# A change to a kernel

A Trainium2 kernel in raw Bass. Each change is traced through the code before it is run; then its result is given, and at the end why.

## The inputs

From the reference program:

~~~python
D_MODEL = 2048
BATCH = 1
SEQ = 256
DEPTH = 2
DEC_BATCH = 8
DEC_SEQ = 8
PAST_LEN = 2048
PAGE_SIZE = 128
N_MIXERS = 2
N_POOL_LAYERS = (DEPTH + 1) // 2
N_MLSTM_LAYERS = DEPTH // 2
POOL_WINDOWS = (2, 4, 8, 16)
N_POOL_GROUPS = len(POOL_WINDOWS)
POOL_GROUP_DIM = D_MODEL // N_POOL_GROUPS
POOL_BUF = max(POOL_WINDOWS) - 1
MLSTM_HEADS = 4
QK_DIM = D_MODEL // 2
V_DIM = D_MODEL
QK_HEAD_DIM = QK_DIM // MLSTM_HEADS
V_HEAD_DIM = V_DIM // MLSTM_HEADS
MLSTM_IN_DIM = 2 * QK_DIM + 2 * V_DIM + 2 * MLSTM_HEADS
CHUNK = 64
GATE_CAP = 15.0
D_FF = 4 * D_MODEL
EPS = 1e-6
kernel_name = "hybrid_pool_mlstm_decoder_step"
_drawn_inputs = setup_inputs
def setup_inputs(seed: int = 0) -> dict:
    key = jax.random.key(seed)
    ks = jax.random.split(key, 20)
    nrm = jax.random.normal
    f32 = jnp.float32
    b_i = 0.1 * nrm(ks[10], (N_MLSTM_LAYERS, MLSTM_HEADS), f32)
    b_f = jnp.linspace(3.0, 6.0, MLSTM_HEADS, dtype=f32)[None, :] + 0.1 * nrm(ks[11], (N_MLSTM_LAYERS, MLSTM_HEADS), f32)
    return {
        "x_prompt": nrm(ks[0], (BATCH, SEQ, D_MODEL), f32),
        "x_sample": nrm(ks[1], (DEC_BATCH, DEC_SEQ, D_MODEL), f32),
        "state_pool": nrm(ks[2], (N_POOL_LAYERS, DEC_BATCH, POOL_BUF, D_MODEL), f32),
        "state_mlstm_C": 0.05 * nrm(ks[3], (N_MLSTM_LAYERS, DEC_BATCH, MLSTM_HEADS, QK_HEAD_DIM, V_HEAD_DIM), f32),
        "state_mlstm_n": 0.1 * nrm(ks[4], (N_MLSTM_LAYERS, DEC_BATCH, MLSTM_HEADS, QK_HEAD_DIM), f32),
        "state_mlstm_m": nrm(ks[5], (N_MLSTM_LAYERS, DEC_BATCH, MLSTM_HEADS), f32),
        "norm_mix": 1.0 + 0.02 * nrm(ks[6], (DEPTH, D_MODEL), f32),
        "norm_ffn": 1.0 + 0.02 * nrm(ks[7], (DEPTH, D_MODEL), f32),
        "norm_final": 1.0 + 0.02 * nrm(ks[8], (D_MODEL,), f32),
        "pool_w": nrm(ks[9], (N_POOL_LAYERS, N_POOL_GROUPS, POOL_GROUP_DIM, POOL_GROUP_DIM), f32) * POOL_GROUP_DIM ** -0.5,
        "pool_scale": 1.0 + 0.02 * nrm(ks[12], (N_POOL_LAYERS, D_MODEL), f32),
        "mlstm_w_in": nrm(ks[13], (N_MLSTM_LAYERS, D_MODEL, MLSTM_IN_DIM), f32) * D_MODEL ** -0.5,
        "mlstm_b_gate": jnp.concatenate([b_i, b_f], axis=-1),
        "mlstm_head_norm": 1.0 + 0.02 * nrm(ks[14], (N_MLSTM_LAYERS, V_DIM), f32),
        "mlstm_w_out": nrm(ks[15], (N_MLSTM_LAYERS, V_DIM, D_MODEL), f32) * V_DIM ** -0.5,
        "ffn_w_up": nrm(ks[16], (DEPTH, D_MODEL, D_FF), f32) * D_MODEL ** -0.5,
        "ffn_w_down": nrm(ks[17], (DEPTH, D_FF, D_MODEL), f32) * D_FF ** -0.5,
    }
def setup_inputs(seed=0):
    import zlib
    import numpy as np
    out = dict(_drawn_inputs(seed))
    spreads = {}
    factors = {}
    for name, (base, spread) in spreads.items():
        noise = np.random.default_rng([zlib.crc32(name.encode()), seed]).standard_normal(out[name].shape)
        drawn = base * np.exp(spread * noise) if base else spread * noise
        out[name] = __import__('jax').numpy.asarray(drawn.astype(out[name].dtype))
    for name, factor in factors.items():
        out[name] = (out[name] * factor).astype(out[name].dtype)
    return out
~~~

## The kernel

This version passes the check below. Parts that the changes do not touch are left out, as marked.

~~~python
from contextlib import ExitStack
import numpy as np
import concourse.bass as bass
from concourse import mybir
F32 = mybir.dt.float32
F32R = mybir.dt.float32r
ACT = mybir.ActivationFunctionType
ALU = mybir.AluOpType
P = 128
D = 2048
KT = D // P
TP, NSEQ, TS = 256, 8, 8
NS = NSEQ * TS
T = TP + NS
TT = 3
ROWS = (P, P, NS)
EPS = 1e-6
RING = 4
# ... lines 19 to 27 left out
NEAR = PAD - TS
B0, B1, BS, BP = 0, P + 16, 2 * P + 16, 2 * P + 16 + NS
B_ALL = BP + NS
HEADS, DK, DV = 4, 256, 512
# ... lines 32 to 34 left out
GP = 32
# ... lines 36 to 39 left out
R_NEGM, R_E, R_WI, R_DEC, R_WK, R_ALL = 0, T, 2 * T, 2 * T + NS, 2 * T + NS + 16, 3 * T + NS + 16
# ... lines 41 to 70 left out
def between(h, c):
    if c == 0:
        return ("num", h, 0)
    if c == 1:
        return ("updp", h, 0)
    pieces = [("turn", h + 1, t) for t in range(TT)] + [None, ("score", h + 1, 0)]
    return pieces[c - 2] if h + 1 < HEADS and c - 2 < len(pieces) else None
def fill_list():
    out = [("cols", 0, 0)] + [("turn", 0, t) for t in range(TT)] + [("score", 0, 0)]
    for h in range(HEADS):
        for b in range(NSEQ):
            out += [between(h, b)] if between(h, b) else []
            out.append(("upd", h, b))
# ... lines 84 to 89 stand in the diff
ITEM = {it: n for n, it in enumerate(ITEMS)}
def c_slot(h, b):
    return (ITEM[h, b] + 3) % C_SLOTS
def c_loads(h, b):
    n = ITEM[h, b]
    return sum(1 for m in range(n % C_SLOTS, n + 1, C_SLOTS) if ITEMS[m][1] != "prompt")
def c_stores(h, b):
    return ITEM[h, b] // C_SLOTS + 1
# ... lines 98 to 100 left out
def bc(ap, shape):
    return ap.unsqueeze(1).broadcast_to(shape)
def build(nc, A, O):
    with ExitStack() as ctx:
# ... lines 105 to 109 left out
        def sem(name):
            return ctx.enter_context(nc.semaphore(name))
# ... lines 112 to 117 left out
        ones = one[:, 0:1].broadcast_to([P, P])
        causal = sb("causal", [P, P])
        causal_s = sb("causal_s", [P, NS])
        seqmask = sb("seqmask", [P, TT, 1 + NSEQ])
# ... lines 122 to 167 left out
        with ExitStack() as r:
            kvp = sb("kvp", [P, 2, DV + DK], F32, r)
            kvs = sb("kvs", [P, DV + DK], F32, r)
            v3 = sb("v3", [P, 2, DV], F32R, r)
            k3 = sb("k3", [P, 2, DK], F32R, r)
# ... lines 173 to 180 left out
            eb = hs[:, 0:448]
# ... lines 182 to 190 left out
            cols = sb("cols", [P, 6, HEADS], F32, r)
            dect = sb("dect", [1 + NSEQ, HEADS], F32, r)
        negm, EW, dec_row = gate_row[:, R_NEGM:R_E], gate_row[:, R_E:R_DEC], gate_row[:, R_DEC:R_WK]
# ... lines 194 to 197 left out
        c_at = [cst[:, 0], cst[:, 1], cst[:, 2], w_raw[:, RING - 1]]
# ... lines 199 to 201 left out
        X = [ctx.enter_context(nc.psum_tensor(f"X{i}", [P, 512], F32)) for i in range(4)]
        x_in = [sem(f"x_in{t}") for t in range(TT)]
# ... lines 204 to 209 left out
        c_in = [sem(f"c_in{i}") for i in range(C_SLOTS)]
        c_out = [sem(f"c_out{i}") for i in range(C_SLOTS)]
# ... lines 212 to 230 left out
        pool_c = sem("pool_chain")
# ... lines 232 to 257 left out
        filled = sem("filled")
        drained = sem("drained")
        drained_a = sem("drained_a")
        eb_exp = sem("eb_exp")
        prep_ok = sem("prep_ok")
# ... lines 263 to 265 left out
        c_hi_ok = sem("c_hi_ok")
        c_lo_ok = sem("c_lo_ok")
# ... lines 268 to 274 stand in the diff
        v3_ok = sem("v3_ok")
        k3_hi_ok = sem("k3_hi_ok")
# ... lines 277 to 279 left out
        x2_turned = sem("x2_turned")
# ... lines 281 to 302 left out
        w_gate = A["mlstm_w_in"][0].rearrange("(k p) n -> p k n", p=P)[:, :, 2 * HEADS * DK + 2 * D:]
# ... lines 304 to 309 left out
        def tok(t):
            return slice(t * P, t * P + ROWS[t])
        def half_of(h):
            return slice(NS * (h % 2), NS * (h % 2) + NS)
        def quarter_of(h, g, n):
            q = (2 * (h % 2) + g + n) % 4
            return slice(q * GP, (q + 1) * GP)
# ... lines 317 to 328 left out
        def scan(eng, link, op):
            for n in range(8):
                w, a, b = 1 << n, scan_p[n % 2], scan_p[1 - n % 2]
                link(eng.tensor_tensor(b[:, P:], a[:, P:], a[:, P - w:P + TP - w], op))
# ... lines 333 to 337 left out
        def _(sp):
            parts = (slice(0, NC), slice(NC, D))
            near = slice(NS, NS + NSEQ * NEAR)
# ... lines 341 to 344 left out
            def gain_load(i, rows, at):
                sp.dma_start(gain[rows, at], A["mix_rows"][rows, at]).then_inc(gain_in[i], 16)
            def residual_load(g):
                sp.dma_start(hT[:, MT * g:MT * g + MT, :], A["x_cols"][:, MT * g:MT * g + MT, :]).then_inc(h_in[g], 16)
            for t in range(TT):
                src = A["x_prompt"][0, t * P:(t + 1) * P, :] if t < 2 else A["x_sample"].rearrange("b t d -> (b t) d")
                sp.dma_start(xrow[0:ROWS[t], t, :], src).then_inc(x_in[t], 16)
            gain_load(0, slice(0, NS), parts[0])
# ... lines 353 to 355 left out
            gain_load(1, slice(0, NS), parts[1])
# ... lines 357 to 364 left out
            gain_load(2, slice(P - GP, P), slice(0, D))
# ... lines 366 to 368 left out
            def state_load(h, b):
                n = ITEM[h, b]
                if n >= C_SLOTS:
                    sp.wait_ge(c_out[c_slot(h, b)], 16 * (c_stores(h, b) - 1))
                elif c_slot(h, b) == C_SLOTS - 1:
                    sp.wait_ge(w_lo_ok, chunk_no(S_QKV + 7, CH - 1) + 1)
# ... lines 375 to 385 stand in the diff
                if h < HEADS:
                    sp.wait_ge(w_lo_ok, chunk_no(S_O, a) - A_RING + 1)
# ... lines 388 to 415 left out
            for h in range(HEADS):
                for c in range(CH):
                    load_o(CH * h + c + A_RING)
                    for it in going:
                        if it + C_SLOTS < len(ITEMS) and ITEMS[it + C_SLOTS][1] != "prompt":
                            state_load(*ITEMS[it + C_SLOTS])
                    going = [ITEM[h, c]]
                    if c == 1:
                        state_store(h, "prompt")
                        going.append(ITEM[h, "prompt"])
                    state_store(h, c)
            for c in range(A_RING, CH):
                if c == RING - 1:
                    sp.wait_ge(c_out[C_SLOTS - 1], 16 * len(ITEMS) // C_SLOTS)
# ... lines 430 to 437 left out
            sp.dma_start(fin_gain, A["norm_final"].rearrange("(o d) -> o d", o=1)[:, D - NC:].broadcast_to([P, NC])).then_inc(fin_in, 16)
            for n, t in enumerate(LAST_TILES):
                rows = tok(t)
                sp.wait_ge(y_done, 2 * n + 1)
                sp.dma_start(O["y_last"][rows, :], yrow[0:ROWS[t], t, D - NC:]).then_inc(y_out, 16)
                sp.wait_ge(y_done, 2 * n + 2)
                sp.dma_start(O["y_first"][:, FT * rows.start:FT * rows.stop], yrow[:, t, 0:FT * ROWS[t]]).then_inc(y_out, 16)
            for i in range(C_SLOTS):
                sp.wait_ge(c_out[i], 16 * len(ITEMS) // C_SLOTS)
# ... lines 447 to 449 left out
            sp.wait_ge(y_out, 16 * 2 * TT)
        @block.gpsimd
        def _(pool):
            n_chain = [0]
            def link(ins):
                n_chain[0] += 1
                ins.then_inc(pool_c, 1)
                pool.wait_ge(pool_c, n_chain[0])
# ... lines 458 to 493 left out
            for at in (0, NS):
                rows = slice(at, at + NS)
# ... lines 496 to 498 left out
            for n in range(4):
                rows = slice(n * GP, (n + 1) * GP)
# ... lines 501 to 515 left out
            def squares(j, base, tiles=KT):
# ... lines 517 to 519 left out
                for k in range(tiles):
# ... lines 521 to 523 left out
                    pool.tensor_tensor(acc[:, :], acc[:, :], sqt[:, :], ALU.add).then_inc(ssq_ok, 1)
                    pool.wait_ge(ssq_ok, KT * j + k + 1)
            link(pool.memset(acc[:, :], 0.0))
            for k in range(KT):
                pool.wait_ge(sq_ok, k + 1)
                pool.tensor_tensor(acc[:, :], acc[:, :], sqt[:, :], ALU.add).then_inc(ssq_ok, 1)
# ... lines 530 to 572 left out
            scan(pool, link, ALU.add)
            link(pool.tensor_copy(nbrow[:, 0:TP], scan_p[0][:, P:]))
            link(pool.tensor_copy(seqs(nbrow), scan_s[1][:, :, 4:]))
            link(pool.tensor_scalar(grow[:, :], grow[:, :], CAP, None, ALU.mult))
            link(pool.tensor_tensor(grow[:, :], grow[:, :], nbrow[:, :], ALU.add))
# ... lines 578 to 580 left out
            link(pool.tensor_copy(scan_p[0][:, P:], grow[:, 0:TP]))
            pool.tensor_copy(scan_s[0][:, :, 4:], seqs(grow)).then_inc(g_ok, 1)
            pool.wait_ge(m_ok, 2)
            m0b = m0[:, :].unsqueeze(2).broadcast_to([HEADS, NSEQ, TS])
            last_s = seqs(mrow)[:, :, TS - 1]
            last_p = mrow[:, TP - 1:TP]
# ... lines 587 to 592 left out
            link(pool.tensor_tensor(gates[:, R_WK:R_WK + TP], grow[:, 0:TP], last_p.broadcast_to([HEADS, TP]), ALU.subtract))
            link(pool.tensor_tensor(seqs(gates, R_WK), seqs(grow),
                                    last_s.unsqueeze(2).broadcast_to([HEADS, NSEQ, TS]), ALU.subtract))
            link(pool.tensor_tensor(mnew[:, 0:1], last_p, nbrow[:, TP - 1:TP], ALU.subtract))
            link(pool.tensor_tensor(mnew[:, 1:], last_s, seqs(nbrow)[:, :, TS - 1], ALU.subtract))
            link(pool.memset(cols[:, :, :], 0.0))
# ... lines 599 to 605 left out
            def rows_of(h):
# ... lines 607 to 609 left out
                pool.dma_start(gate_row[:, :], head_gates[h:h + 1, :].broadcast_to([P, R_WK])).then_inc(rows_in, 16)
            pool.wait_ge(gates_exp, 1)
            pool.dma_start(head_gates, gates[:, 0:R_WK]).then_inc(rows_out, 16)
            pool.wait_ge(rows_out, 16)
# ... lines 614 to 628 stand in the diff
                link(pool.tensor_tensor(s4, att(h), att(h), ALU.mult))
                link(pool.tensor_tensor(s4[:, 0:2], s4[:, 0:2], s4[:, 2:4], ALU.add))
                if h:
                    pool.wait_ge(x3_filled, X3_USES[f"ms{h - 1}"])
                pool.tensor_tensor(hss[:, :], s4[:, 0], s4[:, 1], ALU.add).then_inc(hss_ok, 1)
            def query(h, b):
                n, at = state_no(h, b), slice(b * TS, (b + 1) * TS)
                old = slice((b - 2) % NSEQ * TS, ((b - 2) % NSEQ + 1) * TS)
                pool.wait_ge(q2_ok, 2 * (h + 1))
                if n > 1:
# ... lines 639 to 645 stand in the diff
                    if h and b == 1:
# ... lines 647 to 654 stand in the diff
            pool.dma_start(O["n_sample"][0].rearrange("b h d -> b (h d)"), nrow[1:, :]).then_inc(outs, 16)
            pool.wait_ge(x3_filled, X3_USES["ms3"])
            pool.wait_ge(att_ok, HEADS)
# ... lines 658 to 662 left out
        def _(act):
            shift = [0] * RING
            def split(s, c):
# ... lines 666 to 672 left out
                act.activation(w_hi[:, c % RING], w_raw[:, c % RING], ACT.Copy).then_inc(w_hi_ok, 1)
            def split_o(a):
# ... lines 675 to 678 left out
                act.activation(w_hi[:, o_slot(a)], w_raw[:, o_slot(a)], ACT.Copy).then_inc(w_hi_ok, 1)
            def split_pool(n):
# ... lines 681 to 683 left out
                act.activation(w_hi[:, n % RING], w_raw[:, n % RING], ACT.Copy).then_inc(w_hi_ok, 1)
            def slab(s, after=None, mid=None, last=False):
                for i in range(CH):
# ... lines 687 to 690 left out
                    elif isinstance(s, int) and s == S_OUT and i == 0:
                        split(s, A_LEAD)
                        split(s, LEAD)
                    elif c < CH:
                        split(s, c)
                    elif not last:
# ... lines 697 to 726 left out
            def op_split(j, k, scale):
                act.activation(op_hi[:, k, :], hT[:, k, :], ACT.Copy, scale=scale).then_inc(op_hi_ok, 1)
            def d_hi(g):
                for i in range(MT):
# ... lines 731 to 733 left out
                    act.activation(a_hi[:, k, TP:T], X[i][:, TP:T], ACT.Copy).then_inc(d_hi_ok, 1)
# ... lines 735 to 774 left out
            for j in range(MT):
                s = S_QKV - MT + j
                slab(s, norm_op(s, 1, V_MIX + KT))
                if j == 0:
                    act.wait_ge(small_in, 48)
                    act.wait_ge(gw_lo_ok, 2)
                    for n, at in enumerate((GP, 64)):
                        act.activation(gw_hi[:, :, at:at + HEADS], gw_raw[:, :, n * HEADS:(n + 1) * HEADS],
                                       ACT.Copy).then_inc(gw_hi_ok, 1)
            slab(S_QKV, None, {6: lambda: root(2, Rb[:, :], rv[:, :])})
            act.wait_ge(gz_ok, 3)
            act.activation(grow[:, :], gz[:, 0, :], ACT.Tanh, scale=1.0 / CAP, bias=bgate[:, 0:1]).then_inc(tanh_ok, 1)
            act.activation(gz[:, 1, :], gz[:, 1, :], ACT.Tanh, scale=1.0 / CAP, bias=bgate[:, 1:2]).then_inc(act_c, 1)
            act.wait_ge(act_c, 1)
            act.activation(gz[:, 1, :], gz[:, 1, :], ACT.Exp, scale=-CAP).then_inc(tanh_ok, 1)
            act.wait_ge(tanh_ok, 2)
            act.activation(scan_p[0][:, P:], gz[:, 1, 0:TP], ACT.Ln, bias=1.0).then_inc(tanh_ok, 1)
            act.activation(scan_s[0][:, :, 4:], gz[:, 1, TP:].rearrange("h (b t) -> h b t", t=TS), ACT.Ln,
                           bias=1.0).then_inc(tanh_ok, 1)
# ... lines 794 to 796 left out
            act.activation(gates[:, R_E:], gates[:, R_E:], ACT.Exp).then_inc(gates_exp, 1)
            def prep(h, i):
# ... lines 799 to 813 stand in the diff
                act.wait_ge(r2_inv, h + 1)
# ... lines 815 to 821 stand in the diff
                act.activation(v3[src, g, :], kvs[src, 0:DV], ACT.Copy).then_inc(v3_hi_ok, 1)
                act.activation(v3[quarter_of(h, g, 2), g, :], kvs[src, 0:DV], ACT.Copy).then_inc(v3_hi_ok, 1)
                act.activation(k3[src, g, :], kvs[src, DV:], ACT.Copy).then_inc(k3_hi_ok, 1)
                act.activation(k3[quarter_of(h, g, 1), g, :], kvs[src, DV:], ACT.Copy).then_inc(k3_hi_ok, 1)
            def key(h, b):
                g = b // 4
                if b > 1:
                    act.wait_ge(filled, FILL["upd", h, b - 2])
                elif h:
                    act.wait_ge(filled, FILL["upd", h - 1, NSEQ - 2 + b])
                act.wait_ge(k3_ok, 2 * h + g + 1)
                act.activation(kwb[:, b % 2, :], k3[:, g, :].bitcast(F32), ACT.Copy,
                               scale=parts[:, (2 * h + g) % 4, b % 4:b % 4 + 1]).then_inc(kwb_ok, 1)
            def state_hi(n):
                h, b = n // NSEQ, n % NSEQ
                act.wait_ge(c_in[c_slot(h, b)], 16 * c_loads(h, b))
                if n == 1:
                    act.wait_ge(gemm, used(S_QKV + 7, CH - 1))
                elif n:
                    act.wait_ge(qc_done, n - 1)
                act.activation(c_hi[n % 2], c_at[c_slot(h, b)], ACT.Copy).then_inc(c_hi_ok, 1)
# ... lines 843 to 849 stand in the diff
                z4 = qkv[:, z_block(h):z_block(h) + 4, :]
                act.activation(z4, z4, ACT.Sigmoid).then_inc(ez_ok, 1)
            def att_hi(k):
                act.wait_ge(att_ok, k // 4 + 1)
                act.activation(a_hi[:, k, :], qkv[:, KT + k, :], ACT.Copy).then_inc(att_hi_ok, 1)
# ... lines 855 to 857 left out
            for h in range(HEADS):
                if h:
                    samples_kept(h - 1)
                for c in range(CH):
# ... lines 862 to 864 left out
                    elif h + 1 < HEADS:
# ... lines 866 to 874 left out
                    if c == 1:
                        act.wait_ge(filled, FILL["updp", h, 0])
# ... lines 877 to 882 stand in the diff
                    if state_no(h, c) + 1 < NSEQ * HEADS:
                        state_hi(state_no(h, c) + 1)
# ... lines 885 to 904 left out
            def sample_pairs():
                act.wait_ge(gemm, tile_done(S_END - MT - 1, MT - 1))
                for n, part in enumerate((a_hi, a_lo)):
                    act.activation(s_pair[:, :, n * NS:(n + 1) * NS], part[:, :, TP:T].bitcast(F32), ACT.Copy).then_inc(pair_ok, 1)
# ... lines 909 to 913 left out
            for n, t in enumerate(LAST_TILES):
                rows, r = slice(0, ROWS[t]), rcol[0:ROWS[t], t:t + 1]
                act.wait_ge(last_done, n + 1)
                if t == 2:
                    act.activation(s_half, G[NS:P, t, :], ACT.Copy).then_inc(half_ok, 1)
                    act.wait_ge(both_ok, 1)
                act.activation(relu[rows, 0:2, :].rearrange("p a t -> p (a t)")[:, 0:NC], s_half if t == 2 else G[rows, t, :],
                               ACT.Square, accum_out=scol[rows, t:t + 1]).then_inc(sq_end, 1)
# ... lines 922 to 924 left out
        def _(v):
            n_chain = [0]
            def link(ins):
                n_chain[0] += 1
                ins.then_inc(dve, 1)
                v.wait_ge(dve, n_chain[0])
# ... lines 931 to 961 left out
            def inverse(j, dst, src, n):
                v.tensor_scalar(dst, src, 1.0 / n, EPS, ALU.mult, ALU.add).then_inc(r_inv, 1)
                v.wait_ge(r_inv, 2 * j - 1)
                v.reciprocal(dst, dst).then_inc(r_inv, 1)
            def tile_inverse(t):
                v.wait_ge(x_sq, t + 1)
                r = rcol[0:ROWS[t], t:t + 1]
                v.tensor_scalar(r, xcol[0:ROWS[t], t:t + 1], 1.0 / D, EPS, ALU.mult, ALU.add).then_inc(r0_inv, 1)
# ... lines 970 to 1027 left out
            for g in range(GROUPS):
# ... lines 1029 to 1031 left out
                for m in range(MT):
                    k = MT * g + m
                    v.wait_ge(gemm, pool_tile(g, m))
                    v.scalar_tensor_tensor(out=hT[:, k, :], in0=G[:, m, 0:T], scalar=vec(V_SCALE + k), in1=hT[:, k, :],
                                           op0=ALU.mult, op1=ALU.add).then_inc(evicted, 1)
# ... lines 1037 to 1048 left out
            def add(k0):
                def evict(m):
                    h = hT[:, bass.ds(k0 + m, 1), :]
                    v.tensor_tensor(h, G[:, m:m + 1, 0:T], h, ALU.add).then_inc(evicted, 1)
                return evict
            def add_norm(s, j, col):
                k0 = (s % 4) * MT
                def evict(m):
                    h = hT[:, k0 + m, :]
                    v.tensor_tensor(h, G[:, m, 0:T], h, ALU.add).then_inc(evicted, 1)
# ... lines 1059 to 1063 left out
            def ffn(layer, s0, rj):
# ... lines 1065 to 1073 left out
                with v.Fori(0, MT) as j:
                    slab(s0 + 4 + j, add(j * MT))
                with v.Fori(1, SLICES - 1) as sl:
                    with v.Fori(0, MT) as j:
                        slab(s0 + sl * 8 + j, hidden(s0 + sl * 8 + j, f0 + sl * KT + j * MT))
                    with v.Fori(0, MT) as j:
                        slab(s0 + 4 + sl * 8 + j, add(j * MT))
# ... lines 1081 to 1110 left out
            v.tensor_scalar(mrow[:, 0:TP], scan_p[0][:, P:], 0.0, None, ALU.max).then_inc(m_ok, 1)
            v.tensor_tensor(seqs(mrow), scan_s[1][:, :, 4:], m0[:, :].unsqueeze(2).broadcast_to([HEADS, NSEQ, TS]),
                            ALU.max).then_inc(m_ok, 1)
            with v.Fori(0, 3) as j:
                slab(S_QKV + 4 + j, proj(lambda m: j * MT + (KT + m)))
            def token_gates():
# ... lines 1117 to 1145 stand in the diff
                                           in1=eb[half_of(h), 384:448], op0=ALU.mult, op1=ALU.mult)
                    v.tensor_copy(nts[:, :], X[1][:, 0:18]).then_inc(drained, 1)
                    v.wait_ge(dec_ok, h + 1)
                    for t in range(2):
# ... lines 1150 to 1156 stand in the diff
                                              nts[:, 9 * t + 1:9 * t + 9].unsqueeze(2).broadcast_to([P, NSEQ, TS]), ALU.mult)
                    ins.then_inc(prep_ok, 1)
            slab(S_QKV + 7, proj(lambda m: KT + 12 + m),
                 {0: token_gates, **{i + 1: (lambda i=i: prep(0, i)) for i in range(TT + 2)}})
            def mean_square(h):
                v.wait_ge(x3_filled, X3_USES[f"ms{h}"])
                v.tensor_scalar(r2b[:, :], X[3][:, 0:T], 1.0 / DV, EPS, ALU.mult, ALU.add).then_inc(x3_read, 1)
# ... lines 1164 to 1178 left out
            def samples_out(h):
                v.wait_ge(x2_turned, h + 1)
                v.tensor_tensor(att(h)[:, :, TP:T], X[2][:, 0:4 * NS].rearrange("p (a t) -> p a t", t=NS),
                                bc(rds[:, :], [P, 4, NS]), ALU.mult).then_inc(att_s, 1)
            def state_lo(n):
                h, b = n // NSEQ, n % NSEQ
                v.wait_ge(c_hi_ok, n + 1)
                v.tensor_tensor(c_lo[n % 2], c_at[c_slot(h, b)], c_hi[n % 2].bitcast(F32), ALU.subtract).then_inc(c_lo_ok, 1)
            def group_lo(h, g):
                src = quarter_of(h, g, 0)
                v.wait_ge(v3_hi_ok, 2 * (2 * h + g + 1))
                v.tensor_tensor(v3[quarter_of(h, g, 1), g, :], kvs[src, 0:DV], v3[src, g, :].bitcast(F32),
                                ALU.subtract).then_inc(v3_ok, 1)
                v.wait_ge(k3_hi_ok, 2 * (2 * h + g + 1))
                v.tensor_tensor(k3[quarter_of(h, g, 2), g, :], kvs[src, DV:], k3[src, g, :].bitcast(F32),
# ... lines 1194 to 1201 left out
            def num_out(h):
                v.wait_ge(filled, FILL["num", h, 0])
                for i in range(2):
                    ins = v.tensor_tensor(att(h)[:, 2 * i:2 * i + 2, 0:TP], X[i][:, :].rearrange("p (a t) -> p a t", t=TP),
                                          bc(rd[:, 0:TP], [P, 2, TP]), ALU.mult)
                ins.then_inc(drained, 1)
# ... lines 1208 to 1211 left out
            for h in range(HEADS):
# ... lines 1213 to 1218 left out
                for c in range(CH):
                    if c == 0:
# ... lines 1221 to 1223 left out
                        link(v.tensor_copy(rds[:, :], rd[:, TP:T]))
                        num_out(h)
                    split_o(CH * h + c + A_LEAD)
                    if c == 0:
                        v.wait_ge(x3_filled, X3_USES[f"n{h}"])
# ... lines 1229 to 1241 stand in the diff
                    if c == 6 and h + 1 < HEADS:
                        group_lo(h + 1, 0)
                    if h and c == 3:
# ... lines 1245 to 1258 left out
                    v.wait_ge(filled, FILL["upd", h, c])
                    for t in range(2):
                        st = c_at[c_slot(h, c)][:, t]
                        ins = v.scalar_tensor_tensor(out=st, in0=st, scalar=dec[:, p, 1 + c:2 + c],
                                                     in1=X[t][:, :], op0=ALU.mult, op1=ALU.add)
                    ins.then_inc(drained, 1)
# ... lines 1265 to 1283 left out
            for i in range(C_SLOTS):
                v.wait_ge(c_out[i], 16 * len(ITEMS) // C_SLOTS)
            v.wait_ge(outs, 16 * 4)
            ffn(1, S_FFN1, 3)
            for j in range(MT - 1):
                def evict(m, j=j):
                    k = j * MT + m
                    h = hT[:, k, :]
                    v.tensor_tensor(h, G[:, m, 0:T], h, ALU.add).then_inc(evicted, 1)
# ... lines 1293 to 1302 left out
            for n, t in enumerate(LAST_TILES):
                rows, r = slice(0, ROWS[t]), rcol[0:ROWS[t], t:t + 1]
                v.wait_ge(last_done, n + 1)
                if t == 2:
                    v.wait_ge(half_ok, 1)
                    v.tensor_tensor(s_half, G[0:NS, t, :], s_half, ALU.add).then_inc(both_ok, 1)
# ... lines 1309 to 1313 left out
                v.scalar_tensor_tensor(out=yrow[rows, t, D - NC:], in0=s_half if t == 2 else G[rows, t, :], scalar=r,
                                       in1=fin_gain[rows, :], op0=ALU.mult, op1=ALU.mult).then_inc(y_done, 1)
# ... lines 1316 to 1319 left out
        def _(pe):
            def turn(out, in_, rows=P):
# ... lines 1322 to 1355 left out
            def of_tile(g, i, t):
                f = slice((MT * g + i) * P, (MT * g + i + 1) * P)
                rows, at, b = ((P, slice(0, P + 16), B0), (P, slice(P, TP), B1), (NS + NSEQ * NEAR, slice(TP, T), BS))[t]
# ... lines 1359 to 1366 left out
            def differences(g):
                pe.wait_ge(band_ok, TT * (g + 1))
# ... lines 1369 to 1432 left out
            slab(S_QKV, op_hi, op_lo, None, lambda c: norm_sum(1) if c == 4 else None)
            with pe.Fori(1, 7) as j:
# ... lines 1435 to 1447 stand in the diff
                eye = ident[GP:GP + HEADS, GP:GP + HEADS]
                for t in range(TT):
                    for n, row in enumerate((grow[:, tok(t)], gates[:, R_WK + t * P:R_WK + t * P + ROWS[t]])):
# ... lines 1451 to 1454 left out
                pe.matmul(X[1][0:1 + NSEQ, 0:HEADS], gates[:, R_DEC:R_DEC + 1 + NSEQ], eye,
                          start=True, stop=True).then_inc(filled, 1)
            def prep(h, i):
                q = head_block(h)
                if i < TT:
                    bank_free(("turn", h, i))
                    pe.wait_ge(evicted, tiles_out(S_QKV + (7 if h else 4), MT - 1))
                    rows = slice(0, P) if i < 2 else half_of(h)
                    for n in range(4):
                        turn(X[0][rows, n * P:(n + 1) * P], qkv[:, KT + 4 * h + n, tok(i)])
                    for n in range(2):
                        ins = turn(X[1][rows, n * P:(n + 1) * P], qkv[:, q + 2 + n, tok(i)])
                else:
                    bank_free(("score", h, 0))
                    first = True
                    for rows, a, b, at in ((slice(0, P), 0, TP, 0), (slice(0, P), P, TP, TP), (half_of(h), TP, T, 384)):
                        for t in range(2):
                            pe.matmul(X[0][rows, at:at + b - a], qkv[:, q + 2 + t, a:a + rows.stop - rows.start],
# ... lines 1473 to 1475 left out
                    for t in range(2):
                        ins = pe.matmul(X[1][:, 9 * t:9 * t + 9], nrow[:, h * DK + t * P:h * DK + (t + 1) * P],
                                        ident[0:9, 0:9], start=t == 0, stop=True, skip_group_check=True)
                ins.then_inc(filled, 1)
            slab(S_QKV + 7, op_hi, op_lo, None, lambda c: token_gates() if c == 0 else prep(0, c - 1) if c <= TT + 2 and c != TT + 1 else None)
# ... lines 1481 to 1485 left out
            def samples_turned(h):
# ... lines 1487 to 1490 left out
                ins.then_inc(x2_turned, 1)
            def den(h):
                pe.wait_ge(prep_ok, h + 1)
                if h:
                    pe.wait_ge(x3_read, X3_USES[f"den{h}"] - 1)
                pe.matmul(X[3][:, 0:TP], ones, ST[:, 0:TP], start=True, stop=False, skip_group_check=True)
                pe.matmul(X[3][:, P:TP], ones, ST[:, TP:384], start=False, stop=False, skip_group_check=True)
                pe.matmul(X[3][:, TP:T], one[half_of(h), 0:1].broadcast_to([NS, P]), ST[half_of(h), 384:448], start=False, stop=False,
                          skip_group_check=True)
                for t in range(2):
# ... lines 1501 to 1507 stand in the diff
                    ins = pe.matmul(X[3][0:1 + NSEQ, 0:DK], seqmask[rows, t, :],
                                    kvp[:, t, DV:] if t < 2 else kvs[rows, DV:], start=t == 0, stop=t == TT - 1)
                ins.then_inc(x3_filled, 1)
            def num(h):
                bank_free(("num", h, 0))
                for n in range(4):
                    w = slice(n * P, (n + 1) * P)
                    at = (n % 2) * TP
                    pe.matmul(X[n // 2][:, at:at + TP], kvp[:, 0, w], ST[:, 0:TP], start=n % 2 == 0, stop=False,
                              skip_group_check=True)
                    ins = pe.matmul(X[n // 2][:, at + P:at + TP], kvp[:, 1, w], ST[:, TP:384], start=False, stop=True,
                                    skip_group_check=True)
                ins.then_inc(filled, 1)
            def prompt_state(h):
                bank_free(("updp", h, 0))
                for t in range(2):
                    for i in range(2):
                        ins = pe.matmul(X[t][:, :], kvp[:, i, DV + t * P:DV + (t + 1) * P], kvp[:, i, 0:DV],
                                        start=i == 0, stop=i == 1)
                ins.then_inc(filled, 1)
            def halfway(h, c):
# ... lines 1529 to 1532 left out
                elif c == 1:
                    prompt_state(h)
                elif between(h, c):
                    prep(h + 1, c - 2)
# ... lines 1537 to 1543 stand in the diff
                    s, n = S_O + h, state_no(h, c)
                    pe.wait_ge(w_lo_ok, chunk_no(s, c) + 1)
                    free = (lambda m: pe.wait_ge(evicted, tiles_out(s - 1, m))) if c == 0 else None
                    chunk(o_slot(CH * h + c), op_hi, op_lo, CK * c, c == 0, c == CH - 1, free, None, lambda: halfway(h, c))
# ... lines 1548 to 1553 stand in the diff
                    pe.wait_ge(c_lo_ok, n + 1)
                    pe.wait_ge(qz_ok, 2 * (n + 1))
                    for t in range(2):
                        for i, c2 in enumerate((c_hi[n % 2], c_lo[n % 2])):
# ... lines 1558 to 1560 left out
                    bank_free(("upd", h, c))
                    pe.wait_ge(v3_ok, 2 * h + c // 4 + 1)
                    pe.wait_ge(kwb_ok, n + 1)
# ... lines 1564 to 1571 stand in the diff
            with pe.Fori(1, MT) as j:
                slab(S_OUT + j, a_hi, a_lo)
            ffn(1, S_FFN1, 2)
            def token_sums(x, first, last):
                for t in range(TT):
# ... lines 1577 to 1600 left out
            for c in range(CH - RING):
                pe.wait_ge(w_lo_ok, chunk_no(s, c) + 1)
                for t in range(TT):
# ... lines 1604 to 1609 left out
                if c == 2:
                    for t in range(TT):
# ... lines 1612 to 1647 left out
def kernel(**inputs):
# ... lines 1649 to 1657 left out
    rows = [np.asarray(inputs[name]).reshape(-1, P) for name in ("norm_mix", "norm_ffn", "norm_final", "pool_scale", "mlstm_head_norm")]
# ... lines 1659 to 1670 left out
~~~

## The check

Each version is built for the chip and then run in the instruction-level simulator with its race detector on. The run must end, and the outputs must be finite and agree with the reference within bounds. A version can fail by a data race, a semaphore race, a deadlock, NaN or inf, wrong values, a read of memory that it has not written, or a refusal by the build. The simulator fills memory that was never written with NaN and refuses most reads of bytes that still belong to an earlier tile.

## Change 1, to the kernel above

~~~diff
--- before.py
+++ after.py
@@ -84,6 +84,7 @@
     return out
 FILL = {f: n + 1 for n, f in enumerate(fill_list())}
 ACT_FILL = {f: n + 1 for n, f in enumerate([f for f in fill_list() if f[0] in ("turn", "updp")])}
+DVE_FILL = {f: n + 1 for n, f in enumerate([f for f in fill_list() if f[0] not in ("turn", "updp")])}
 X3_USES = {u: n + 1 for n, u in enumerate(["den0", "n0", "den1", "n1", "ms0", "den2", "n2", "ms1", "den3", "n3", "ms2", "ms3"])}
 ITEMS = [(h, b) for h in range(HEADS) for b in (0, "prompt", *range(1, NSEQ))]
 C_SLOTS = 4
@@ -268,7 +269,7 @@
         q2_ok = sem("q2_ok")
         qz_ok = sem("qz_ok")
         att_s = sem("att_s")
-        kw_ok = sem("kw_ok")
+        parts_set = sem("parts_set")
         hss_ok = sem("hss_ok")
         ez_ok = sem("ez_ok")
         v3_hi_ok = sem("v3_hi_ok")
@@ -375,11 +376,10 @@
                 sp.dma_start(c_at[c_slot(h, b)], c_dram[b, h]).then_inc(c_in[c_slot(h, b)], 16)
             def state_store(h, b):
                 if b == "prompt":
-                    sp.wait_ge(drained, FILL["updp", h, 0])
                     sp.wait_ge(drained_a, ACT_FILL["updp", h, 0])
                     sp.dma_start(c_new_p[h], c_at[c_slot(h, b)]).then_inc(c_out[c_slot(h, b)], 16)
                 else:
-                    sp.wait_ge(drained, FILL["upd", h, b])
+                    sp.wait_ge(drained, DVE_FILL["upd", h, b])
                     sp.dma_start(c_new[b, h], c_at[c_slot(h, b)]).then_inc(c_out[c_slot(h, b)], 16)
             def load_o(a):
                 h, c = a // CH, a % CH
@@ -614,15 +614,7 @@
             rows_of(0)
             pool.wait_ge(filled, FILL["cols", 0, 0])
             link(pool.memset(v3[:, :, :].bitcast(F32), 0.0))
-            link(pool.memset(k3[:, :, :].bitcast(F32), 0.0))
-            def weigh_keys(h):
-                pool.wait_ge(drained, FILL["turn", h, 2])
-                kp, ks = kvp[:, :, DV:], kvs[half_of(h), DV:]
-                pool.tensor_tensor(kp, kp, cols[:, 1:4:2, h].unsqueeze(2).broadcast_to([P, 2, DK]),
-                                   ALU.mult).then_inc(kw_ok, 1)
-                pool.wait_ge(kw_ok, 2 * h + 1)
-                pool.tensor_scalar(ks, ks, cols[half_of(h), 5, h:h + 1], None, ALU.mult).then_inc(kw_ok, 1)
-                pool.wait_ge(kw_ok, 2 * h + 2)
+            pool.memset(k3[:, :, :].bitcast(F32), 0.0).then_inc(parts_set, 1)
             def head_squares(h):
                 pool.wait_ge(att_s, h + 1)
                 s4 = qkv[:, sq_block(h):sq_block(h) + 4, :]
@@ -639,7 +631,6 @@
                     pool.wait_ge(qc_done, n - 1)
                 pool.memset(qz[n % 2][:, :, :, old].bitcast(F32), 0.0).then_inc(qz_ok, 1)
                 pool.tensor_copy(qz[n % 2][:, :, :, at], q2[:, :, :, at]).then_inc(qz_ok, 1)
-            weigh_keys(0)
             for h in range(HEADS):
                 for b in range(NSEQ):
                     query(h, b)
@@ -647,8 +638,6 @@
                         head_squares(h - 1)
                     if h + 1 < HEADS and b == 0:
                         rows_of(h + 1)
-                    if h + 1 < HEADS and b == 4:
-                        weigh_keys(h + 1)
             head_squares(HEADS - 1)
             pool.wait_ge(x3_read, X3_USES[f"n{HEADS - 1}"])
             pool.dma_start(O["n_prompt"][0].rearrange("b h d -> b (h d)"), nrow[0:1, :]).then_inc(outs, 16)
@@ -799,15 +788,22 @@
                 p = h % 2
                 if i < TT:
                     act.wait_ge(filled, FILL["turn", h, i])
-                    if i < 2:
-                        act.activation(kvp[:, i, 0:DV], X[0][:, :], ACT.Copy).then_inc(drained_a, 1)
-                    else:
-                        act.activation(kvs[half_of(h), 0:DV], X[0][half_of(h), :], ACT.Copy).then_inc(drained_a, 1)
+                    act.wait_ge(drained, DVE_FILL["cols", 0, 0])
+                    rows = slice(0, P) if i < 2 else half_of(h)
+                    to = kvp[:, i] if i < 2 else kvs[rows]
+                    act.activation(to[:, 0:DV], X[0][rows, :], ACT.Copy)
+                    act.activation(to[:, DV:], X[1][rows, 0:DK], ACT.Copy, scale=cols[rows, 2 * i + 1, h:h + 1]).then_inc(drained_a, 1)
                 elif i == TT:
                     act.wait_ge(rows_in, 16 * (h + 1))
                     act.activation(dec[:, p, :], dec_row, ACT.Copy).then_inc(dec_ok, 1)
+                    if h:
+                        act.wait_ge(prep_ok, h)
+                    if h > 1:
+                        act.wait_ge(x2_turned, h - 1)
+                    act.activation(eb[:, P:TP], negm[:, P:TP], ACT.Exp, bias=cols[:, 0, h:h + 1]).then_inc(eb_exp, 1)
                     act.wait_ge(eb_ok, h + 1)
-                    act.activation(eb[:, 0:384], eb[:, 0:384], ACT.Exp).then_inc(eb_exp, 1)
+                    diagonal = eb[:, 0:384].rearrange("p (a n) -> p a n", n=P)[:, 0:3:2, :]
+                    act.activation(diagonal, diagonal, ACT.Exp).then_inc(eb_exp, 1)
                     act.activation(eb[half_of(h), 384:448], eb[half_of(h), 384:448], ACT.Exp).then_inc(eb_exp, 1)
             slab(S_QKV + 7, None, {i + 1: (lambda i=i: prep(0, i)) for i in range(TT + 1)})
             def root2(h):
@@ -815,7 +811,7 @@
                 act.activation(r2b[:, :], r2b[:, :], ACT.Sqrt).then_inc(r2_ok, 1)
             def group_hi(h, g):
                 act.wait_ge(drained_a, ACT_FILL["turn", h, 2])
-                act.wait_ge(kw_ok, 2 * h + 2)
+                act.wait_ge(parts_set, 1)
                 if h:
                     act.wait_ge(filled, FILL["upd", h - 1, 4 * g + 3])
                 src = quarter_of(h, g, 0)
@@ -843,7 +839,7 @@
             def samples_kept(h):
                 act.wait_ge(qc_done, NSEQ * (h + 1))
                 if h + 1 < HEADS:
-                    act.wait_ge(drained, FILL["score", h + 1, 0])
+                    act.wait_ge(drained, DVE_FILL["score", h + 1, 0])
                 act.activation(hs[:, :], X[2][:, :], ACT.Copy).then_inc(hs_kept, 1)
             def gate(h):
                 act.wait_ge(evicted, tiles_out(S_O + h, MT - 1))
@@ -877,6 +873,7 @@
                         n = ITEM[h, "prompt"]
                         if n >= C_SLOTS:
                             act.wait_ge(c_out[c_slot(h, "prompt")], 16 * (c_stores(h, "prompt") - 1))
+                        act.activation(c_at[c_slot(h, "prompt")][:, 0], X[0][:, :], ACT.Copy)
                         act.activation(c_at[c_slot(h, "prompt")][:, 1], X[1][:, :], ACT.Copy).then_inc(drained_a, 1)
                     elif h + 1 < HEADS and 1 < c < TT + 4:
                         prep(h + 1, c - 2)
@@ -1117,29 +1114,22 @@
                 v.wait_ge(filled, FILL["cols", 0, 0])
                 v.tensor_copy(cols[:, :, :], X[0][:, 0:24].rearrange("p (a h) -> p a h", h=HEADS))
                 v.tensor_copy(dect[:, :], X[1][0:1 + NSEQ, 0:HEADS]).then_inc(drained, 1)
-                v.wait_ge(drained, FILL["cols", 0, 0])
+                v.wait_ge(drained, DVE_FILL["cols", 0, 0])
             def prep(h, i):
                 p = h % 2
-                if i < TT:
-                    v.wait_ge(filled, FILL["turn", h, i])
-                    if i < 2:
-                        v.tensor_copy(kvp[:, i, DV:], X[1][:, 0:DK]).then_inc(drained, 1)
-                    else:
-                        v.tensor_copy(kvs[half_of(h), DV:], X[1][half_of(h), 0:DK]).then_inc(drained, 1)
-                elif i == TT:
+                if i == TT:
                     v.wait_ge(rows_in, 16 * (h + 1))
                     if h:
                         v.wait_ge(prep_ok, h)
                     v.scalar_tensor_tensor(out=eb[:, 0:P], in0=negm[:, 0:P], scalar=cols[:, 0, h:h + 1], in1=causal[:, :],
                                            op0=ALU.add, op1=ALU.add)
-                    v.tensor_scalar(eb[:, P:TP], negm[:, P:TP], cols[:, 0, h:h + 1], None, ALU.add)
                     v.scalar_tensor_tensor(out=eb[:, TP:384], in0=negm[:, P:TP], scalar=cols[:, 2, h:h + 1],
                                            in1=causal[:, :], op0=ALU.add, op1=ALU.add)
                     v.scalar_tensor_tensor(out=eb[half_of(h), 384:448], in0=negm[half_of(h), TP:T], scalar=cols[half_of(h), 4, h:h + 1],
                                            in1=causal_s[half_of(h), :], op0=ALU.add, op1=ALU.add).then_inc(eb_ok, 1)
-                else:
+                elif i == TT + 1:
                     v.wait_ge(filled, FILL["score", h, 0])
-                    v.wait_ge(eb_exp, 2 * h + 2)
+                    v.wait_ge(eb_exp, 3 * h + 3)
                     v.scalar_tensor_tensor(out=ST[:, 0:384], in0=X[0][:, 0:384], scalar=QSCALE, in1=eb[:, 0:384],
                                            op0=ALU.mult, op1=ALU.mult)
                     v.scalar_tensor_tensor(out=ST[half_of(h), 384:448], in0=X[0][half_of(h), 384:448], scalar=QSCALE,
@@ -1150,7 +1140,7 @@
                         ins = v.scalar_tensor_tensor(out=qw[:, t, :], in0=qkv[:, head_block(h) + t, TP:T], scalar=QSCALE,
                                                      in1=EW[:, T:T + NS], op0=ALU.mult, op1=ALU.mult)
                     link(ins)
-                    v.wait_ge(drained, FILL["score", h, 0])
+                    v.wait_ge(drained, DVE_FILL["score", h, 0])
                     for t in range(2):
                         ins = v.tensor_tensor(qn[:, t, :].rearrange("p (b t) -> p b t", t=TS),
                                               qw[:, t, :].rearrange("p (b t) -> p b t", t=TS),
@@ -1229,13 +1219,7 @@
                         nh = nrow[:, h * DK:(h + 1) * DK]
                         v.scalar_tensor_tensor(out=nh, in0=nh, scalar=dect[:, h:h + 1], in1=X[3][0:1 + NSEQ, 0:DK],
                                                op0=ALU.mult, op1=ALU.add).then_inc(x3_read, 1)
-                    if c == 1:
-                        v.wait_ge(filled, FILL["updp", h, 0])
-                        n = ITEM[h, "prompt"]
-                        if n >= C_SLOTS:
-                            v.wait_ge(c_out[c_slot(h, "prompt")], 16 * (c_stores(h, "prompt") - 1))
-                        v.tensor_copy(c_at[c_slot(h, "prompt")][:, 0], X[0][:, :]).then_inc(drained, 1)
-                    elif h + 1 < HEADS and 1 < c < TT + 4:
+                    if h + 1 < HEADS and 1 < c < TT + 4:
                         prep(h + 1, c - 2)
                     if c == 2:
                         group_lo(h, 1)
@@ -1435,13 +1419,12 @@
                 slab(S_QKV + j, op_hi, op_lo)
             order = fill_list()
             def bank_free(f):
-                n = order.index(f)
-                if n:
-                    pe.wait_ge(drained, n)
-                    for e in reversed(order[:n]):
-                        if e in ACT_FILL:
-                            pe.wait_ge(drained_a, ACT_FILL[e])
-                            break
+                done = order[:order.index(f)]
+                by_dve, by_act = ([e for e in done if e in by] for by in (DVE_FILL, ACT_FILL))
+                if by_dve:
+                    pe.wait_ge(drained, DVE_FILL[by_dve[-1]])
+                if by_act:
+                    pe.wait_ge(drained_a, ACT_FILL[by_act[-1]])
             def token_gates():
                 pe.wait_ge(gates_exp, 1)
                 pe.wait_ge(gz_ok, 3)
@@ -1501,7 +1484,7 @@
                     ins = pe.matmul(X[3][:, TP:T], ones, qn[:, t, :], start=False, stop=t == 1, skip_group_check=True)
                 ins.then_inc(x3_filled, 1)
             def keys_sum(h):
-                pe.wait_ge(kw_ok, 2 * h + 2)
+                pe.wait_ge(drained_a, ACT_FILL["turn", h, 2])
                 pe.wait_ge(x3_read, X3_USES[f"n{h}"] - 1)
                 for t in range(TT):
                     rows = slice(0, P) if t < 2 else half_of(h)
@@ -1537,7 +1520,6 @@
                 elif c == CH - 1 and h + 1 < HEADS:
                     den(h + 1)
             den(0)
-            keys_sum(0)
             for h in range(HEADS):
                 p = h % 2
                 for c in range(CH):
@@ -1548,6 +1530,7 @@
                     if h and c == 2:
                         head_norm_sum(h - 1)
                     if c == 0:
+                        keys_sum(h)
                         if h:
                             pe.wait_ge(att_s, h)
                         pe.matmul(X[2][:, :], ST[half_of(h), 384:512], kvs[half_of(h), 0:DV], start=True, stop=False)
@@ -1564,8 +1547,6 @@
                     for t in range(2):
                         ins = pe.matmul(X[t][:, :], kwb[:, c % 2, t * P:(t + 1) * P], v3[:, c // 4, :], start=True, stop=True)
                     ins.then_inc(filled, 1)
-                if h + 1 < HEADS:
-                    keys_sum(h + 1)
             samples_turned(HEADS - 1)
             slab(S_OUT, a_hi, a_lo, lambda k: pe.wait_ge(att_lo_ok, k + 1),
                  lambda c: head_norm_sum(HEADS - 1) if c == 2 else None)
~~~

### Trace

1. The hunks in order.
   - `DVE_FILL` numbers the fills other than "turn" and "updp".
   - `kw_ok` becomes `parts_set`.
   - `state_store` waits on `drained_a` alone for "prompt", and on `DVE_FILL` for the others.
   - Pool loses `weigh_keys`; the k3 memset increments `parts_set`.
   - ScalarE takes whole "turn" evictions (X[0], X[1] into kvp/kvs, keys scaled by `cols`), writes `eb[:, P:TP]` itself, and takes both halves of "updp".
   - `group_hi` waits on `parts_set`; `samples_kept` uses `DVE_FILL`.
   - VectorE loses "turn", the eb middle block and "updp"; its `eb_exp` target is 3h+3.
   - PE gets a new `bank_free`, a new wait in `keys_sum`, and `keys_sum(h)` at c == 0 of head h.

2. Do the counts of `drained` agree with its increments? The fill list starts cols, turn×3, score0, num0, upd(0,0), updp0, upd(0,1), so `DVE_FILL` gives cols 1, score0 2, num0 3, upd(0,0) 4, upd(0,1) 5. VectorE increments once in `token_gates`, once at the `nts` copy, once in `num_out`, and once per upd. In head 0 the last trips are upd(0,5)=9, score1=10 (c == 6), upd(0,6)=11, upd(0,7)=12. VectorE runs `prep(h + 1, 4)` at c == 6 before that upd, so the orders match. In head 3, `between` gives only num and updp, so the count is num plus eight upds. No gap.

3. `drained_a`: turn0 gives 1, 2, 3, updp0 is 4, turn1 gives 5 to 7, updp1 is 8. ScalarE issues turn evictions through `prep` at c = 2, 3, 4 and updp at c == 1, one increment each, on the second activation. Is the first activation covered? The Trainium skill says in its PSUM page that the ScalarE queue is strict FIFO, and the increment fires when the later activation completes. Both streams pass through the same pipeline in order, and the VectorE upd pair relies on the same shape. Covered.

4. New `bank_free`. For "turn" (1,0), done ends at upd(0,1): `by_dve[-1]` gives drained ≥ 5 and `by_act[-1]` is updp0, drained_a ≥ 4. For "upd" (0,1), it is drained ≥ 4 and drained_a ≥ 4. For "score" 0, drained ≥ 1 and drained_a ≥ 3. Every earlier reader of X[0] and X[1] is done before PE writes, and each fill has one reading engine, so ScalarE and VectorE never share a bank at once.

5. Key weighting. The old code used `cols[:, 1:4:2, h]` and `cols[half_of(h), 5, h]`. The new index `2 * i + 1` gives 1, 3, 5 with the same rows. Is `cols` written first? VectorE copies it before its first `drained` increment, and `act.wait_ge(drained, DVE_FILL["cols", 0, 0])` closes that. A per-partition scale with Copy is legal and `key` already has it. X[1] is fp32 with 256 columns.

6. Overwriting kvp. ScalarE writes kvp for head h+1 after `filled` for turn(h+1, 0). PE has by then issued num(h), `prompt_state(h)` and `keys_sum(h)`, all in head h at c = 0 and 1; matmuls complete in program order. The half of kvs written at turn (h+1, 2) held head h-1. Its readers are `group_hi` on ScalarE itself, `group_lo` (its results had to reach PE through `v3_ok` and `kwb_ok` for the fills of head h-1), and PE matmuls of head h-1. Ordered.

7. Removed waits. `group_hi` needs v3 and k3 zeroed: the v3 memset is linked, so Pool waits for it before issuing the k3 memset, whose completion raises `parts_set`. Pool's following `query` writes only qz. PE reads `seqmask` in `keys_sum`, formerly covered by `kw_ok`; now the gate chain (`gates_exp`, filled cols, drained, drained_a) stands behind it. The lines that set seqmask are left out.

8. The eb block. `diagonal` takes a = 0 and 2 of three 128-blocks: columns 0:128 and 256:384. The middle block is exp(negm + cols[:, 0, h]), equal to the old add followed by Exp, as neither had a causal term there. Who else uses those bytes? eb is `hs[:, 0:448]`. At prep(1, 3), nothing has been kept in hs; `prep_ok` ≥ 1 says VectorE has read eb of head 0. At prep(2, 3), in head 1, hs holds `samples_kept(0)`; `x2_turned` ≥ 1 is head 0's turn. At prep(3, 3), `x2_turned` ≥ 2 is head 1's. The indices are right.

9. `eb_exp` has three increments per head: 3, 6, 9, 12, and VectorE waits for 3h+3. ScalarE now reads `negm` from `gate_row` itself. May `rows_of(h+1)` overwrite it early? Its waits are partly left out; VectorE's own EW reads for head h come after the `eb_exp` wait in `prep`, so any wait that covers those covers ScalarE's read too.

10. Updp into `c_at`. Head 0: n = 1, slot 0, no wait needed. Head 3: n = 28, slot 3, wait c_out ≥ 16·7. The same wait stood before both halves earlier. The DMA then waits for drained_a ≥ 4, 8, 12, 16, hence both halves. upd on VectorE uses another slot.

11. Moving `keys_sum`. X[3] order is den0, n0, den1 (head 0, c == 7), n1 (head 1, c == 0), ms0 (c == 2): it still matches `X3_USES`. Does VectorE's wait on n{h} at c == 0 cross PE? VectorE first passes `num_out(h)`, filled inside chunk (h, 0), and `split_o` runs ahead by `A_LEAD`. PE then finishes that chunk and needs only x3_read of den{h}, which VectorE reads before. The state fills of c = 0 come after `keys_sum`. The head-end evictions are among the left-out lines; nothing printed closes a cycle. ScalarE's waits on `prep_ok` h and `x2_turned` h-1 concern earlier heads.

12. Weighing it: the riskiest new access is ScalarE's write of `eb[:, P:TP]` over hs, closed by `act.wait_ge(x2_turned, h - 1)` with `act.wait_ge(prep_ok, h)`. Counts, bank ordering and key indices hold on the printed lines. Residual risk is a left-out wait that still counts `drained`, `eb_exp` or `kw_ok` the old way. The forecast is a pass.

Verdict before the run: it passes the check (chance of passing: 83 in 100).

### Result

The version passed the check. It also gave the right result on a Trainium2 chip.

## Why change 1 passed

A near version failed with a data race:

~~~text
RaceCondition: Single-core race (core 0)
WRITE(v3) without proper synchronization with prior op WRITE(v3) which is Pool instruction #342, but this WRITE is only synchronized with Pool instructions through #337.
Prior Instruction I-1406 :  PL Memset wait:S[filled]>=1 out=[dt.float32@v3_set:[[1024, 128], [1, 1024]]] mode=Const constant=0  update:S[pool_chain]++1
Current Instruction I-2828 : ACT Activation wait:S[drained_a]>=3 out=[dt.float32r@v3_set:[[1024, 32], [1, 512]]] in=[dt.float32@kvs_set:[[768, 32], [1, 512]], 0, 1, 0] func=ActivationFunctionType.Copy  update:S[v3_hi_ok]++1
~~~

From that version to this one:

~~~diff
--- before.py
+++ after.py
@@ -270,4 +270,5 @@
         qz_ok = sem("qz_ok")
         att_s = sem("att_s")
+        parts_set = sem("parts_set")
         hss_ok = sem("hss_ok")
         ez_ok = sem("ez_ok")
@@ -614,5 +615,5 @@
             pool.wait_ge(filled, FILL["cols", 0, 0])
             link(pool.memset(v3[:, :, :].bitcast(F32), 0.0))
-            link(pool.memset(k3[:, :, :].bitcast(F32), 0.0))
+            pool.memset(k3[:, :, :].bitcast(F32), 0.0).then_inc(parts_set, 1)
             def head_squares(h):
                 pool.wait_ge(att_s, h + 1)
@@ -811,4 +812,5 @@
             def group_hi(h, g):
                 act.wait_ge(drained_a, ACT_FILL["turn", h, 2])
+                act.wait_ge(parts_set, 1)
                 if h:
                     act.wait_ge(filled, FILL["upd", h - 1, 4 * g + 3])
~~~

The place most easily broken is the zeroing of `v3` and `k3`. In the old kernel `group_hi` waited on `kw_ok`, which Pool raised in `weigh_keys` after both linked memsets, so a wait about key weighting also covered the zeroing. Moving the weighting to ScalarE removes that wait. What is left, `drained_a`, is raised by ScalarE's own evictions and says nothing about these two memsets.

The near version shows this. I-1406, the Pool memset of `v3`, updates only `pool_chain`. I-2828, ScalarE's copy into `v3`, waits for `drained_a` >= 3 and is synchronized with Pool only through #337, while the memset is #342. A late memset could wipe the copied values.

This version adds `act.wait_ge(parts_set, 1)` in `group_hi`. The increment sits on the `k3` memset. `link` makes Pool wait for the completion of the `v3` memset before the `k3` memset is issued, so `parts_set` at 1 means both are finished. `group_lo` and PE then follow through `v3_hi_ok`, `k3_hi_ok` and `v3_ok`.

The deciding rule, that a write needs a wait reaching the earlier write on another engine, comes from the message; the skill's overview agrees that engines synchronize only through semaphores.

The trace in hindsight. One detail is false: step 5 gives X[1] 256 columns, but it is declared `[P, 512]`; the key eviction reads 256 of them, `0:DK`. This does not touch the step's conclusion. Step 7 decided it: `group_hi` needs v3 and k3 zeroed, and `parts_set` tells it so. The near version linked the v3 memset before the k3 memset too; what it lacked was a wait in `group_hi` on Pool. Step 12 ranks the `eb` write as riskiest; the near run points to the `v3` zeroing instead. Recounted and right: `drained` 9 to 12 at the end of head 0, `drained_a` 4, 8, 12, 16, `eb_exp` 3, 6, 9, 12, and item 28 in slot 3 with a wait of 16·7. Steps 7 (`seqmask`), 9 (`rows_of`) and 11 (head-end evictions) rested on left-out lines; the pass settles those doubts for the simulator, and the chip run gave right values.

To carry over. When work moves off an engine and its semaphore goes, list every earlier write of that engine which the removed wait also covered, such as a buffer's zeroing, and find for each the wait that now orders it before the next writer.
